# Two transformer layers with memory attention, spatial gating and gated FFNs

A Trainium2 kernel in Tile, and a series of changes to it. Each change is traced through the code, then its result is given.

`build` runs two transformer layers over 256 tokens of width 1024. Weights arrive as units, all but the first four through `Stream`: the sync queue loads up to `RAW_BUFS` raw tiles ahead, and `piece` splits each of these units into a high F32R part by `nc.scalar.copy` and a low part by `nc.vector.tensor_sub`. Most products are three PE passes over these parts, accumulated in PSUM tiles tagged `acc` and `mm` with four banks each. The scalar, vector and GPSIMD engines do softmax, layer norm and activations in SBUF tiles that share slots by tag. PE instructions keep the order of the code through `manual_schedule`, and the waits between engines follow from which tiles each instruction reads and writes.

## The inputs

The reference program's inputs, by name, type and shape:

~~~text
x: float32 [1, 256, 1024]
mem: float32 [1, 256, 1024]
a_w_in: float32 [1, 1024, 1792]
a_ln_v_g: float32 [1, 768]
a_ln_v_b: float32 [1, 768]
a_w_s: float32 [1, 12, 128, 128]
a_b_s: float32 [1, 12, 128]
b_w_in: float32 [1, 1024, 2560]
w_mem_kv: float32 [2, 1024, 512]
w_mix_out: float32 [2, 1024, 1024]
ln_mix_g: float32 [2, 1024]
ln_mix_b: float32 [2, 1024]
w_ffn_in: float32 [2, 1024, 5632]
w_ffn_out: float32 [2, 2816, 1024]
ln_ffn_g: float32 [2, 1024]
ln_ffn_b: float32 [2, 1024]
~~~

## The kernel

This version passes the check below.

~~~python
import numpy as np
import concourse.bass as bass
import concourse.tile as tile
from concourse import mybir
from concourse.masks import make_identity
F32 = mybir.dt.float32
F32R = mybir.dt.float32r
BF16 = mybir.dt.bfloat16
AF = mybir.ActivationFunctionType
ALU = mybir.AluOpType
AX = mybir.AxisListType
PSUM = bass.MemoryType.PSUM
P = 128
D = 1024
T = 256
KT = D // P
W_MIX = 768
W_MEM = 256
HD = 64
D_FF = 2816
PIECES = ((0, 512), (512, 1024))
LAST_PIECES = ((0, 512), (512, 768), (768, 1024))
PASSES = ((0, 0), (0, 1), (1, 0))
WARM = 30
RAW_BUFS = 3
SPLIT_BUFS = 5
NFF = D_FF // 256
ALPHA = 4.0 ** 0.25
EPS = 1e-5
NEG = -1e30
def weight_units():
    u = [(f"v{i}", 2 * W_MIX) for i in range(4)]
    u += [(n, 2048) for n in ("qm0", "u0", "u1", "u2", "km0", "vm0")]
    u += [(f"o0_{i}", 2048) for i in range(4)]
    u += [("km1", 2048), ("vm1", 2048)]
    u += ffn_units(0, 1)
    u += [(f"bv{i}", 2 * W_MIX) for i in range(4)]
    u += [("qm1", 2048)]
    u += [(f"qk{i}", 2048) for i in range(6)]
    u += [(f"o1_{i}", 2048) for i in range(4)]
    u += ffn_units(1, 1)
    return u
def ffn_units(l, ahead):
    u = []
    for c in range(NFF):
        u += [(f"g{l}_{c}", 2048), (f"f{l}_{c}", 2048)]
        if c >= ahead and c <= NFF - 3:
            u += [(f"w{l}_{c - ahead}", 2048)]
    u += [(f"w{l}_{c}", 2048) for c in range(NFF - 3, NFF)]
    return u
OFFS = {}
_o = 0
for _n, _c in weight_units():
    OFFS[_n] = (_o, _c)
    _o += P * _c
W_TOTAL = _o
class Stream:
    def __init__(self, nc, rawp, splp, wflat, split, first):
        self.nc, self.rawp, self.splp, self.wflat, self.split = nc, rawp, splp, wflat, split
        self.units = weight_units()
        self.names = [n for n, _ in self.units]
        self.raw, self.hl = {}, {}
        self.loaded = self.split_u = first
        self.pos = 0
        self.finished = set()
        self.oldest = 0
    def unit_ap(self, name):
        off, n = OFFS[name]
        return self.wflat[off:off + P * n].rearrange("(p n) -> p n", p=P)
    def load_ahead(self):
        while self.loaded < len(self.units) and self.loaded < self.split_u + RAW_BUFS:
            name, n = self.units[self.loaded]
            raw = self.rawp.tile([P, 2048], F32, tag="raw", name=f"raw_{name}")
            self.nc.sync.dma_start(raw[:, :n], self.unit_ap(name))
            self.raw[name] = raw
            self.loaded += 1
    def piece(self):
        if self.split_u >= len(self.units) or self.split_u >= self.oldest + SPLIT_BUFS:
            return False
        self.load_ahead()
        name, n = self.units[self.split_u]
        if self.pos == 0:
            self.hl[name] = self.splp.tile([P, 2, 2048], F32R, tag="spl", name=f"spl_{name}")
        step = 512 if n == 2048 else 768
        hl, raw, c = self.hl[name], self.raw[name], self.pos
        self.split(hl[:, 0, c:c + step], hl[:, 1, c:c + step], raw[:, c:c + step])
        self.pos += step
        if self.pos == n:
            self.pos = 0
            self.split_u += 1
            self.load_ahead()
        return True
    def get(self, name):
        i = self.names.index(name)
        while self.split_u <= i:
            assert self.piece(), name
        return self.hl[name]
    def done(self, name):
        self.finished.add(name)
        while self.oldest < len(self.names) and self.names[self.oldest] in self.finished:
            self.oldest += 1
def build(nc, tc, ins, out):
    ET = mybir.EngineType
    with (
        tc.tile_pool(name="const", bufs=1) as const,
        tc.tile_pool(name="raw", bufs=RAW_BUFS) as rawp,
        tc.tile_pool(name="spl", bufs=SPLIT_BUFS) as splp,
        tc.tile_pool(name="act", bufs=1) as actp,
        tc.tile_pool(name="small", bufs=8) as small,
        tc.tile_pool(name="ps", bufs=4, space=PSUM) as ps,
        tc.manual_schedule(engines={ET.PE}),
    ):
        def split(hi, lo, src):
            nc.scalar.copy(hi, src)
            nc.vector.tensor_sub(lo, src, hi.bitcast(F32))
        def acc_tile(name):
            return ps.tile([P, 512], F32, tag="acc", name=name)
        def mm_tile(name):
            return ps.tile([P, 512], F32, tag="mm", name=name)
        def work_tile(name):
            return actp.tile([P, 512], F32, tag="work", name=name, bufs=10)
        def sm(name, n=1):
            return small.tile([P, n], F32, tag=f"sm{n}", name=name, bufs=2 if n > 2 else 8)
        def bcast_row(row, n):
            return row.rearrange("(o n) -> o n", o=1).to_broadcast([P, n])
        def flat(s):
            return s.rearrange("p a b -> p (a b)") if len(s.shape) == 3 else s
        stream = Stream(nc, rawp, splp, ins["w"], split, first=4)
        def mm(o, lhsT, rhs, start, stop):
            nc.tensor.matmul(o, lhsT, rhs, start=start, stop=stop)
        va = [[acc_tile(f"va{tt}{h}") for h in range(2)] for tt in range(2)]
        xT = actp.tile([P, 2, KT, T], F32R, tag="xT", name="x0T")
        xraw = actp.tile([P, 2, D], F32, tag="gb", name="x0raw").rearrange("p a (k t) -> p (a k) t", t=T)
        warm = const.tile([P, P], BF16, name="warm")
        nc.vector.memset(warm, 0.0)
        mhalf = const.tile([P, 1], F32, name="mhalf")
        nc.vector.memset(mhalf, -0.5)
        wt = mm_tile("warmup")
        for i in range(WARM):
            nc.tensor.matmul(wt[:, :P], warm, warm, start=True, stop=True)
        ident = const.tile([P, P], F32, name="ident")
        make_identity(nc, ident)
        identb = const.tile([P, P], BF16, name="identb")
        nc.gpsimd.tensor_copy(identb, ident)
        maskb = const.tile([P, 3, P], BF16, name="maskb")
        nc.gpsimd.memset(maskb, 0.0)
        nc.gpsimd.affine_select(
            out=maskb, in_=maskb, compare_op=ALU.is_ge, fill=NEG, base=0,
            pattern=[[0, 3], [-1, P]], channel_multiplier=1)
        nc.gpsimd.memset(maskb[:, 1, :], 0.0)
        vws = []
        for i in range(4):
            raw = rawp.tile([P, 2048], F32, tag="raw", name=f"raw_v{i}")
            hl = splp.tile([P, 2, 2048], F32R, tag="spl", name=f"spl_v{i}")
            vws.append(hl)
            for k in range(2):
                kk = 2 * i + k
                nc.sync.dma_start(xraw[:, kk, :], ins["xT"][kk * P:(kk + 1) * P, :])
                nh = 2 if kk == 0 else 1
                cuts = [(k * W_MIX + h * W_MIX // nh, k * W_MIX + (h + 1) * W_MIX // nh) for h in range(nh)]
                for c0, c1 in cuts:
                    nc.sync.dma_start(raw[:, c0:c1], stream.unit_ap(f"v{i}")[:, c0:c1])
                split(xT[:, 0, kk, :], xT[:, 1, kk, :], xraw[:, kk, :])
                for c0, c1 in cuts:
                    split(hl[:, 0, c0:c1], hl[:, 1, c0:c1], raw[:, c0:c1])
                w = hl[:, :, :2 * W_MIX].rearrange("p s (k c) -> p s k c", k=2)
                for h in range(2):
                    for n, (a, b) in enumerate(PASSES):
                        for tt in range(2):
                            mm(va[tt][h][:, :384], xT[:, a, kk, tt * P:(tt + 1) * P], w[:, b, k, h * 384:(h + 1) * 384],
                               kk == 0 and n == 0, kk == KT - 1 and n == 2)
            stream.done(f"v{i}")
        def x_of(t):
            return lambda s, k: t[:, s, k, :]
        def ws_proj(pst, w, xs, cols=(0, 1)):
            wv = w.rearrange("p s (k c) -> p s k c", k=KT)
            for j in cols:
                for k in range(KT):
                    for n, (a, b) in enumerate(PASSES):
                        mm(pst[:, j % pst.shape[1], :], wv[:, a, k, j * P:(j + 1) * P], xs(b, k),
                           k == 0 and n == 0, k == KT - 1 and n == 2)
        def ts_pass(pst, xs, wsl, tt, first, last):
            for n, (a, b) in enumerate(PASSES):
                mm(pst, xs(a)[:, tt * P:(tt + 1) * P], wsl(b), first and n == 0, last and n == 2)
        class LayerNorm:
            def __init__(self, tt, xres, acc, nm):
                self.tt, self.r, self.acc, self.nm = tt, xres[tt], acc, nm
                self.stats = sm(f"st{nm}{tt}", 18)
                self.n = 0
            def piece(self, i):
                c0, c1 = PIECES[i]
                nc.vector.scalar_tensor_tensor(
                    self.r[:, c0:c1], self.r[:, c0:c1], ALPHA, self.acc[c0 // 512][:, c0 % 512:c0 % 512 + c1 - c0],
                    ALU.mult, ALU.add)
                self.sums(c0, c1)
            def sums(self, c0, c1):
                nc.vector.bn_stats(self.stats[:, 6 * self.n:6 * self.n + 6], self.r[:, c0:c1])
                self.n += 1
            def finish(self, gb, store=False):
                r, tt = self.r, self.tt
                mv = sm(f"mv{self.nm}{tt}", 2)
                nc.vector.bn_aggr(mv, self.stats[:, :6 * self.n])
                rs = sm(f"rs{self.nm}{tt}")
                nc.vector.tensor_scalar_add(rs, mv[:, 1:2], EPS)
                nc.gpsimd.tensor_tensor(rs, rs, mhalf, ALU.pow)
                for i, (c0, c1) in enumerate(LAST_PIECES if store else PIECES):
                    sl = slice(c0, c1)
                    nc.vector.scalar_tensor_tensor(r[:, sl], r[:, sl], mv[:, 0:1], gb[:, 0, sl], ALU.subtract, ALU.mult)
                    nc.vector.scalar_tensor_tensor(r[:, sl], r[:, sl], rs, gb[:, 1, sl], ALU.mult, ALU.add)
                    if store:
                        (nc.scalar if i % 2 else nc.sync).dma_start(out[tt * P:(tt + 1) * P, sl], r[:, sl])
        def transpose_x(tt, xres, xT_new, nm):
            for h in range(2):
                pt = mm_tile(f"pt{nm}{tt}{h}")
                for k in range(4):
                    nc.tensor.transpose(pt[:, k * P:(k + 1) * P], xres[tt][:, (4 * h + k) * P:(4 * h + k + 1) * P], ident)
                sl = slice(tt * P, (tt + 1) * P)
                split(xT_new[:, 0, 4 * h:4 * h + 4, sl], xT_new[:, 1, 4 * h:4 * h + 4, sl],
                      pt.rearrange("p (k t) -> p k t", k=4))
        def load_gb(l, which):
            t = actp.tile([P, 2, D], F32, tag="gb", name=f"gb{l}{which}")
            nc.sync.dma_start(t[:, 0, :], bcast_row(ins[f"ln_{which}_g"][l, :], D))
            nc.sync.dma_start(t[:, 1, :], bcast_row(ins[f"ln_{which}_b"][l, :], D))
            return t
        class Softmax:
            def __init__(self, s, parts, nm):
                self.p, self.parts = work_tile(f"p{nm}"), parts
                self.z = sm(f"z{nm}", 2)
                m = sm(f"m{nm}", 2)
                if len({hi - lo for lo, hi in parts}) == 1:
                    nc.vector.tensor_reduce(m, s.rearrange("p (n k) -> p n k", n=len(parts)), AX.X, ALU.max, negate=True)
                else:
                    for i, (lo, hi) in enumerate(parts):
                        nc.vector.tensor_reduce(m[:, i:i + 1], s[:, lo:hi], AX.X, ALU.max, negate=True)
                for i, (lo, hi) in enumerate(parts):
                    nc.scalar.activation(self.p[:, lo:hi], s[:, lo:hi], AF.Exp, bias=m[:, i:i + 1], accum_out=self.z[:, i:i + 1])
            def normalise(self):
                nc.vector.reciprocal(self.z, self.z)
                for i, (lo, hi) in enumerate(self.parts):
                    nc.vector.tensor_scalar_mul(self.p[:, lo:hi], self.p[:, lo:hi], self.z[:, i:i + 1])
        def mem_scores(qa, k, nm, psum_tile):
            ka, kl = k
            pr = []
            for h in range(4):
                c, par = h // 2, h % 2
                s = psum_tile[h](f"s{nm}{h}")
                for q in range(2):
                    score_mms(s[:, q * 256:(q + 1) * 256], qa[c][:, par, q * P:(q + 1) * P], ka[c][:, par, :], kl[:, c, :], par)
                pr.append(Softmax(s, [(0, 256), (256, 512)], f"{nm}{h}"))
            return pr
        def mem_transposes(pr, nm, hs=range(4)):
            pts = []
            for h in hs:
                t = mm_tile(f"ptm{nm}{h}")
                for q in range(2):
                    for k in range(2):
                        nc.tensor.transpose(t[:, k * 256 + q * P:k * 256 + (q + 1) * P],
                                            pr[h].p[:, q * 256 + k * P:q * 256 + (k + 1) * P], ident)
                sb = work_tile(f"pTm{nm}{h}")
                nc.scalar.copy(sb, t)
                pts.append(sb)
            return pts
        def mem_pv(pts, vm, mix, nm):
            for pair in range(2):
                o = mm_tile(f"pvm{nm}{pair}")
                for k in range(2):
                    for j in range(2):
                        h = 2 * pair + j
                        mm(o[HD * j:HD * j + HD, :T], vm[:, k, h * HD:(h + 1) * HD], pts[h][:, k * 256:(k + 1) * 256],
                           k == 0, k == 1)
                split(mix[6 + pair][:, 0, :], mix[6 + pair][:, 1, :], o[:, :T])
        def mem_v(name, memx):
            w = stream.get(name)
            wv = w.rearrange("p s (k c) -> p s k c", k=KT)
            t = mm_tile(f"p{name}").rearrange("p (t c) -> p t c", t=2)
            sb = actp.tile([P, 2, W_MEM], F32, tag="vm", name=f"s{name}")
            def part(tt):
                for k in range(KT):
                    ts_pass(t[:, tt, :], lambda a: memx(a, k), lambda b: wv[:, b, k, :], tt, k == 0, k == KT - 1)
                if tt == 1:
                    nc.scalar.copy(sb, t)
                    stream.done(name)
                return sb
            return part
        def rows(par):
            return slice(HD * par, HD * par + HD), slice(HD - HD * par, 2 * HD - HD * par)
        def stack_q(qa, t):
            for par in range(2):
                own, other = rows(par)
                nc.scalar.mul(qa(par)[own], t[own], 0.125)
                nc.vector.scalar_tensor_tensor(qa(par)[other], t[own], 0.125, qa(par)[own].bitcast(F32),
                                               ALU.mult, ALU.subtract)
        def stack_k(ka, kl, t):
            for par in range(2):
                own, other = rows(par)
                nc.scalar.copy(ka(par)[own], t[own])
                nc.scalar.copy(ka(par)[other], t[own])
                nc.vector.tensor_sub(kl[own], t[own], ka(par)[own].bitcast(F32))
        def score_mms(s, q, k, kl, par, start=True):
            own, _ = rows(par)
            mm(s, q, k, start, False)
            mm(s, q[own], kl[own], False, True)
        def proj_t(name, xs):
            t = mm_tile(f"h{name}").rearrange("p (j t) -> p j t", j=2)
            ws_proj(t, stream.get(name), xs)
            stream.done(name)
            return t
        def mem_q(name, xs):
            qa = [actp.tile([P, 2, T], F32R, tag=f"qm{c}", name=f"q{name}{c}") for c in range(2)]
            t = proj_t(name, xs)
            for c in range(2):
                stack_q(lambda par: qa[c][:, par, :], t[:, c, :])
            return qa
        def mem_k(name, memx):
            ka = [actp.tile([P, 2, T], F32R, tag=f"mix{6 + c}", name=f"k{name}{c}") for c in range(2)]
            kl = actp.tile([P, 2, T], F32R, tag="km", name=f"kl{name}")
            t = proj_t(name, memx)
            for c in range(2):
                stack_k(lambda par: ka[c][:, par, :], kl[:, c, :], t[:, c, :])
            return ka, kl
        def acc_mms(acc, lhs, rhs, first, last):
            for a in range(2):
                for b in range(2 - a):
                    for h in range(2):
                        mm(acc[h], lhs(a), rhs(b, h * 512, h * 512 + 512), first and a == 0 and b == 0, last and a == 1)
        def closing(acc, terms, ln):
            for p, (c0, c1) in enumerate(PIECES):
                for i, (lhs, rhs) in enumerate(terms):
                    for a in range(2):
                        for b in range(2 - a):
                            mm(acc[c0 // 512][:, c0 % 512:c0 % 512 + c1 - c0], lhs(a), rhs(b, c0, c1),
                               False, i == len(terms) - 1 and a == 1)
                ln.piece(p)
        class OutProj:
            def __init__(self, l, mix, nm):
                self.l, self.mix, self.nm = l, mix, nm
                self.acc = [[acc_tile(f"op{nm}{tt}{h}") for h in range(2)] for tt in range(2)]
            def term(self, tt, k):
                def rhs(b, c0, c1):
                    w = stream.get(f"o{self.l}_{k // 2}").rearrange("p s (k c) -> p s k c", k=2)
                    return w[:, b, k % 2, c0:c1]
                return lambda a: self.mix[k][:, a, tt * P:(tt + 1) * P], rhs
            def step(self, tt, ks, first=False):
                for i, k in enumerate(ks):
                    acc_mms(self.acc[tt], *self.term(tt, k), first and i == 0, False)
            def close(self, tt, ks, xres, gb):
                ln = LayerNorm(tt, xres, self.acc[tt], self.nm)
                closing(self.acc[tt], [self.term(tt, k) for k in ks], ln)
                if tt == 1:
                    for i in range(4):
                        stream.done(f"o{self.l}_{i}")
                ln.finish(gb)
        class Ffn:
            def __init__(self, l, xs, xres, nm):
                self.l, self.xs, self.xres, self.nm = l, xs, xres, nm
                self.hts, self.acc = {}, None
            def alloc(self):
                self.acc = [[acc_tile(f"fo{self.nm}{tt}{h}") for h in range(2)] for tt in range(2)]
            def ht_tile(self, c):
                if c not in self.hts:
                    self.hts[c] = actp.tile([P, 2, 512], F32R, tag="hm", name=f"ht{self.nm}{c}", bufs=4).rearrange(
                        "p s (k t) -> p s k t", k=2)
                return self.hts[c]
            def chunk_in(self, c):
                l, nm = self.l, self.nm
                pg = mm_tile(f"pg{nm}{c}").rearrange("p (j t) -> p j t", j=2)
                ws_proj(pg, stream.get(f"g{l}_{c}"), self.xs)
                stream.done(f"g{l}_{c}")
                sg = work_tile(f"sg{nm}{c}")
                nc.scalar.activation(sg, flat(pg), AF.Silu)
                pu = mm_tile(f"pu{nm}{c}").rearrange("p (j t) -> p j t", j=2)
                ws_proj(pu, stream.get(f"f{l}_{c}"), self.xs)
                stream.done(f"f{l}_{c}")
                nc.vector.tensor_mul(sg, sg, flat(pu))
                ht = self.ht_tile(c)
                src = sg.rearrange("p (k t) -> p k t", k=2)
                split(ht[:, 0], ht[:, 1], src)
            def chunk_in_tm(self, c, tt, pt, part):
                name = f"{'gf'[part]}{self.l}_{c}"
                w = stream.get(name).rearrange("p s (k c) -> p s k c", k=KT)
                for k in range(KT):
                    ts_pass(pt[:, part * 256:part * 256 + 256], lambda a: self.xs(a, k), lambda b: w[:, b, k, :], tt,
                            k == 0, k == KT - 1)
                if tt == 1:
                    stream.done(name)
                if part == 0:
                    return None
                sg = work_tile(f"sg{self.nm}{c}{tt}")
                nc.scalar.activation(sg[:, :256], pt[:, :256], AF.Silu)
                nc.vector.tensor_mul(sg[:, :256], sg[:, :256], pt[:, 256:512])
                def finish():
                    ht = self.ht_tile(c)
                    tp = mm_tile(f"tp{self.nm}{c}{tt}")
                    for k in range(2):
                        nc.tensor.transpose(tp[:, k * P:(k + 1) * P], sg[:, k * P:(k + 1) * P], ident)
                    sl = slice(tt * P, (tt + 1) * P)
                    split(ht[:, 0, :, sl], ht[:, 1, :, sl], tp[:, :2 * P].rearrange("p (k t) -> p k t", k=2))
                return finish
            def term(self, c, k, tt):
                def rhs(b, c0, c1):
                    w = stream.get(f"w{self.l}_{c}").rearrange("p s (k c) -> p s k c", k=2)
                    return w[:, b, k, c0:c1]
                return lambda a: self.hts[c][:, a, k, tt * P:(tt + 1) * P], rhs
            def chunk_out(self, c, last=False):
                for tt in range(2):
                    for k in range(2):
                        acc_mms(self.acc[tt], *self.term(c, k, tt), c == 0 and k == 0, last and tt == 1 and k == 1)
                stream.done(f"w{self.l}_{c}")
            def end_tile(self, tt, mid=None):
                for c in range(NFF - 3, NFF - 1):
                    for k in range(2):
                        acc_mms(self.acc[tt], *self.term(c, k, tt), False, False)
                    if tt == 1:
                        stream.done(f"w{self.l}_{c}")
                if mid:
                    mid()
                ln = LayerNorm(tt, self.xres, self.acc[tt], self.nm)
                closing(self.acc[tt], [self.term(NFF - 1, k, tt) for k in range(2)], ln)
                if tt == 1:
                    stream.done(f"w{self.l}_{NFF - 1}")
                return ln
            def last_tile(self, tt):
                ln = LayerNorm(tt, self.xres, self.acc[tt], self.nm)
                for h, (c0, c1) in enumerate(PIECES):
                    nc.vector.scalar_tensor_tensor(ln.r[:, c0:c1], ln.r[:, c0:c1], ALPHA, self.acc[tt][h], ALU.mult, ALU.add)
                terms = [self.term(c, k, tt) for c in range(NFF - 3, NFF) for k in range(2)]
                for c0, c1 in LAST_PIECES:
                    t = mm_tile(f"last{c0}")[:, :c1 - c0]
                    for i, (lhs, rhs) in enumerate(terms):
                        for n, (a, b) in enumerate(PASSES):
                            mm(t, lhs(a), rhs(b, c0, c1), i == 0 and n == 0, i == len(terms) - 1 and n == 2)
                    nc.vector.tensor_add(ln.r[:, c0:c1], ln.r[:, c0:c1], t)
                    ln.sums(c0, c1)
                return ln
        xs = x_of(xT)
        memT = []
        def memx(s, k):
            return memT[k // 2][:, s, k % 2, :]
        stream.get("qm0")
        gv = actp.tile([P, 2, D], F32, tag="gb", name="gv")[:, :, :W_MIX]
        nc.sync.dma_start(gv[:, 0, :], bcast_row(ins["a_ln_v_g"][0, :], W_MIX))
        nc.sync.dma_start(gv[:, 1, :], bcast_row(ins["a_ln_v_b"][0, :], W_MIX))
        mraws = []
        for i in range(4):
            mraw = work_tile(f"mraw{i}")
            nc.sync.dma_start(mraw.rearrange("p (k t) -> p k t", k=2),
                              ins["memT"][2 * i * P:(2 * i + 2) * P, :].rearrange("(k p) t -> p k t", p=P))
            mraws.append(mraw)
        wsT = actp.tile([P, 2, D], F32, tag="xres", name="wsT").rearrange("p a c -> p (a c)")[:, :12 * P]
        wsT = wsT.rearrange("p (g t) -> p g t", g=12)
        nc.sync.dma_start(wsT, ins["wsT"])
        nc.gpsimd.affine_select(
            out=wsT, in_=wsT, compare_op=ALU.is_ge, fill=0.0, base=0,
            pattern=[[0, 12], [1, P]], channel_multiplier=-1)
        bsB = actp.tile([P, 6, P], F32, tag="bsB", name="bsB")
        for j in range(2):
            nc.sync.dma_start(bsB[j * HD:(j + 1) * HD, :, :], ins["bs"][j:j + 1, :, :].to_broadcast([HD, 6, P]))
        qm = mem_q("qm0", xs)
        vn = actp.tile([P, 2, W_MIX], F32, tag="vbig", name="vn")
        stv = [sm(f"stv{tt}", 18)[:, :12] for tt in range(2)]
        for h in range(2):
            for tt in range(2):
                sl = slice(h * 384, (h + 1) * 384)
                nc.scalar.activation(vn[:, tt, sl], va[tt][h][:, :384], AF.Gelu_apprx_tanh)
                nc.vector.bn_stats(stv[tt][:, 6 * h:6 * h + 6], vn[:, tt, sl])
        uT = []
        for i in range(3):
            pu = mm_tile(f"pu{i}").rearrange("p (j t) -> p j t", j=2)
            ws_proj(pu, stream.get(f"u{i}"), xs)
            stream.done(f"u{i}")
            uT.append(work_tile(f"uT{i}"))
            nc.scalar.activation(uT[i], flat(pu), AF.Gelu_apprx_tanh)
        for j in range(4):
            t = actp.tile([P, 2, 512], F32R, tag="hm", name=f"memT{j}", bufs=4)
            split(t[:, 0, :], t[:, 1, :], mraws[j])
            memT.append(t.rearrange("p s (k t) -> p s k t", k=2))
        km = mem_k("km0", memx)
        for tt in range(2):
            mv = sm(f"mvv{tt}", 2)
            nc.vector.bn_aggr(mv, stv[tt])
            rs = sm(f"rsv{tt}")
            nc.vector.tensor_scalar_add(rs, mv[:, 1:2], EPS)
            nc.gpsimd.tensor_tensor(rs, rs, mhalf, ALU.pow)
            nc.vector.scalar_tensor_tensor(vn[:, tt, :], vn[:, tt, :], mv[:, 0:1], gv[:, 0, :], ALU.subtract, ALU.mult)
            nc.vector.scalar_tensor_tensor(vn[:, tt, :], vn[:, tt, :], rs, gv[:, 1, :], ALU.mult, ALU.add)
        mix = [actp.tile([P, 2, T], F32R, tag=f"mix{k}", name=f"mix0_{k}") for k in range(6)]
        for jj in range(3):
            sv = acc_tile(f"sv{jj}").rearrange("p (j c t) -> p j c t", j=2, c=2)
            for j in range(2):
                for c in range(2):
                    for g2 in range(2):
                        g = 2 * (2 * jj + j) + g2
                        mm(sv[g2 * HD:(g2 + 1) * HD, j, c, :], vn[:, c, g * HD:(g + 1) * HD], wsT[:, g, :], True, True)
            wk = work_tile(f"gt{jj}").rearrange("p (j c t) -> p j c t", j=2, c=2)
            bias = bsB[:, 2 * jj:2 * jj + 2, :].rearrange("p (j o) t -> p j o t", o=1).to_broadcast([P, 2, 2, P])
            nc.vector.tensor_add(wk, sv, bias)
            wf = wk.rearrange("p j c t -> p (j c t)")
            nc.vector.tensor_mul(wf, wf, uT[jj])
            for j in range(2):
                split(mix[2 * jj + j][:, 0, :], mix[2 * jj + j][:, 1, :], wf[:, j * T:(j + 1) * T])
        vm_part = mem_v("vm0", memx)
        vm = vm_part(0)
        pr = mem_scores(qm, km, "m0", (acc_tile, acc_tile, mm_tile, mm_tile))
        mix += [actp.tile([P, 2, T], F32R, tag=f"mix{k}", name=f"mix0_{k}") for k in range(6, KT)]
        vm_part(1)
        for p in pr:
            p.normalise()
        op = OutProj(0, mix, "a")
        op.step(0, [0, 1], first=True)
        xr = actp.tile([P, 2, D], F32, tag="xres", name="xres")
        xres = [xr[:, tt, :] for tt in range(2)]
        for tt in range(2):
            nc.sync.dma_start(xres[tt], ins["x"][tt * P:(tt + 1) * P, :])
        gb = load_gb(0, "mix")
        op.step(0, [2, 3, 4])
        pts = mem_transposes(pr, "0")
        op.step(0, [5])
        mem_pv(pts, vm, mix, "0")
        op.step(1, [0], first=True)
        op.close(0, [6, 7], xres, gb)
        x1T = actp.tile([P, 2, KT, T], F32R, tag="xT", name="x1T")
        op.step(1, range(1, 6))
        op.close(1, [6, 7], xres, gb)
        transpose_x(0, xres, x1T, "a")
        km1 = mem_k("km1", memx)
        vm_part = mem_v("vm1", memx)
        vm1 = vm_part(0)
        transpose_x(1, xres, x1T, "a")
        vm_part(1)
        ffn = Ffn(0, x_of(x1T), xres, "f")
        for c in range(NFF):
            ffn.chunk_in(c)
            if c == 1:
                ffn.alloc()
            if c == 4:
                gb = load_gb(0, "ffn")
            if 1 <= c <= NFF - 3:
                ffn.chunk_out(c - 1)
        x2T = actp.tile([P, 2, KT, T], F32R, tag="xT", name="x2T")
        ffn.end_tile(0).finish(gb)
        ffn.end_tile(1, lambda: transpose_x(0, xres, x2T, "b")).finish(gb)
        xs = x_of(x2T)
        vt = actp.tile([P, 2, W_MIX], F32, tag="vbig", name="vt")
        for tt in range(2):
            acc = [acc_tile(f"bv{tt}{h}") for h in range(2)]
            for k in range(KT):
                if tt == 0 and k == 7:
                    transpose_x(1, xres, x2T, "b")
                w = stream.get(f"bv{k // 2}")[:, :, :2 * W_MIX].rearrange("p s (k c) -> p s k c", k=2)
                for h in range(2):
                    ts_pass(acc[h][:, :384], lambda a: xs(a, k), lambda b: w[:, b, k % 2, h * 384:(h + 1) * 384], tt,
                            k == 0, k == KT - 1)
                if tt == 1 and k % 2:
                    stream.done(f"bv{k // 2}")
            for h in range(2):
                (nc.scalar.copy if h else nc.vector.tensor_copy)(vt[:, tt, h * 384:(h + 1) * 384], acc[h][:, :384])
        qm = mem_q("qm1", xs)
        mix = [actp.tile([P, 2, T], F32R, tag=f"mix{k}", name=f"mix1_{k}") for k in range(6)]
        qks, prs, pTs = {}, {}, {}
        def qk_half(hp, j):
            t = (acc_tile if j else mm_tile)(f"qk{hp}{j}")[:, :T].rearrange("p (j t) -> p j t", j=1)
            ws_proj(t, stream.get(f"qk{hp}"), xs, (j,))
            t = t[:, 0, :]
            if j == 0:
                st = actp.tile([P, 2, 512], F32R, tag="hm", name=f"qks{hp}", bufs=4).rearrange("p a (b t) -> p a b t", b=2)
                kl = actp.tile([P, 2, T], F32R, tag="km", name=f"kl{hp}")[:, 0, :]
                qks[hp] = st, kl
                stack_q(lambda par: st[:, 0, par, :], t)
            else:
                stream.done(f"qk{hp}")
                st, kl = qks[hp]
                stack_k(lambda par: st[:, 1, par, :], kl, t)
        def scores(hp):
            st, kl = qks[hp]
            ss = []
            for par in range(2):
                s = acc_tile(f"s{hp}{par}")
                own, _ = rows(par)
                q, k = st[:, 0, par, :], st[:, 1, par, :]
                mm(s[:, :384], identb, maskb.rearrange("p a b -> p (a b)"), True, False)
                mm(s[:, 0:128], q[:, 0:128], k[:, 0:128], False, False)
                mm(s[:, 0:128], q[own, 0:128], kl[own, 0:128], False, False)
                mm(s[:, 128:384], q[:, 128:256], k, False, False)
                mm(s[:, 128:384], q[own, 128:256], kl[own], False, True)
                ss.append(s)
            return [Softmax(s, [(0, 128), (128, 384)], f"b{hp}{j}") for j, s in enumerate(ss)]
        def att_t(hp):
            pts = []
            for j in range(2):
                t = mm_tile(f"pt{hp}{j}")
                for c in range(3):
                    nc.tensor.transpose(t[:, c * P:(c + 1) * P], prs[hp][j].p[:, c * P:(c + 1) * P], ident)
                sb = work_tile(f"pT{hp}{j}")
                nc.scalar.copy(sb[:, :384], t[:, :384])
                pts.append(sb)
            return pts
        def att_pv(hp):
            o = mm_tile(f"pv{hp}")
            for j in range(2):
                h = 2 * hp + j
                rows = slice(j * HD, (j + 1) * HD)
                mm(o[rows, 0:256], vt[:, 0, h * HD:(h + 1) * HD], pTs[hp][j][:, 0:256], True, False)
                mm(o[rows, 128:256], vt[:, 1, h * HD:(h + 1) * HD], pTs[hp][j][:, 256:384], False, True)
            split(mix[hp][:, 0, :], mix[hp][:, 1, :], o[:, :256])
        pts = []
        for i in range(6):
            qk_half(i, 0)
            if i in (1, 2):
                for p in pr_mem[2 * i - 2:2 * i]:
                    p.normalise()
            if i >= 2:
                pTs[i - 2] = att_t(i - 2)
            if i >= 1:
                prs[i - 1] = scores(i - 1)
                for p in prs[i - 1]:
                    p.normalise()
            qk_half(i, 1)
            if i == 0:
                pr_mem = mem_scores(qm, km1, "m1", (acc_tile, acc_tile, mm_tile, mm_tile))
                mix += [actp.tile([P, 2, T], F32R, tag=f"mix{k}", name=f"mix1_{k}") for k in range(6, KT)]
            if i >= 2:
                att_pv(i - 2)
            if i in (1, 2):
                pts += mem_transposes(pr_mem, "1", (2 * i - 2, 2 * i - 1))
            if i == 2:
                gb = load_gb(1, "mix")
            if i == 3:
                mem_pv(pts, vm1, mix, "1")
        op = OutProj(1, mix, "c")
        op.step(0, [6, 7], first=True)
        pTs[4] = att_t(4)
        prs[5] = scores(5)
        for p in prs[5]:
            p.normalise()
        op.step(0, [0])
        att_pv(4)
        op.step(0, [1])
        pTs[5] = att_t(5)
        op.step(0, [2])
        att_pv(5)
        op.step(1, [6], first=True)
        op.step(0, [3])
        op.close(0, [4, 5], xres, gb)
        op.step(1, [7, 0, 1, 2, 3])
        x3T = actp.tile([P, 2, KT, T], F32R, tag="xT", name="x3T")
        transpose_x(0, xres, x3T, "c")
        op.close(1, [4, 5], xres, gb)
        ffn = Ffn(1, x_of(x3T), xres, "g")
        pt = {}
        fin = []
        def tm(c, tt, part):
            if part == 0:
                pt[c, tt] = mm_tile(f"tm{c}{tt}")
            f = ffn.chunk_in_tm(c, tt, pt[c, tt], part)
            if f:
                fin.append(f)
        tm(0, 0, 0)
        tm(0, 0, 1)
        tm(1, 0, 0)
        transpose_x(1, xres, x3T, "c")
        tm(1, 0, 1)
        tm(0, 1, 0)
        fin.pop(0)()
        tm(0, 1, 1)
        fin.pop(0)()
        tm(1, 1, 0)
        fin.pop(0)()
        tm(1, 1, 1)
        ffn.alloc()
        ffn.chunk_out(0)
        fin.pop(0)()
        for c in range(2, NFF):
            ffn.chunk_in(c)
            if c == 4:
                gb = load_gb(1, "ffn")
            if c <= NFF - 3:
                ffn.chunk_out(c - 1, last=(c == NFF - 3))
        ffn.end_tile(0).finish(gb, store=True)
        ffn.last_tile(1).finish(gb, store=True)
def _cols(w, k0, k1, c0, c1):
    n = k1 - k0
    return w[k0 * P:k1 * P, c0:c1].reshape(n, P, c1 - c0).transpose(1, 0, 2).reshape(P, -1)
def _pack(inp):
    a, b = inp["a_w_in"][0], inp["b_w_in"][0]
    kv, wo, fi, fo = inp["w_mem_kv"], inp["w_mix_out"], inp["w_ffn_in"], inp["w_ffn_out"]
    blk = {}
    for i in range(4):
        blk[f"v{i}"] = _cols(a, 2 * i, 2 * i + 2, W_MIX, 2 * W_MIX)
        blk[f"bv{i}"] = _cols(b, 2 * i, 2 * i + 2, 2 * W_MIX, 3 * W_MIX)
    blk["qm0"] = _cols(a, 0, KT, 2 * W_MIX, 2 * W_MIX + W_MEM)
    blk["qm1"] = _cols(b, 0, KT, 3 * W_MIX, 3 * W_MIX + W_MEM)
    for i in range(3):
        blk[f"u{i}"] = _cols(a, 0, KT, 256 * i, 256 * i + 256)
    for l in range(2):
        blk[f"km{l}"] = _cols(kv[l], 0, KT, 0, W_MEM)
        blk[f"vm{l}"] = _cols(kv[l], 0, KT, W_MEM, 2 * W_MEM)
        for i in range(4):
            blk[f"o{l}_{i}"] = _cols(wo[l], 2 * i, 2 * i + 2, 0, D)
        for c in range(NFF):
            blk[f"g{l}_{c}"] = _cols(fi[l], 0, KT, 256 * c, 256 * c + 256)
            blk[f"f{l}_{c}"] = _cols(fi[l], 0, KT, D_FF + 256 * c, D_FF + 256 * c + 256)
            blk[f"w{l}_{c}"] = _cols(fo[l], 2 * c, 2 * c + 2, 0, D)
    for i in range(6):
        q = b[:, 128 * i:128 * i + 128]
        k = b[:, W_MIX + 128 * i:W_MIX + 128 * i + 128]
        blk[f"qk{i}"] = _cols(np.concatenate([q, k], axis=1), 0, KT, 0, 256)
    flat = np.concatenate([blk[n].reshape(-1) for n, _ in weight_units()])
    return {
        "w": flat,
        "x": np.ascontiguousarray(inp["x"][0]),
        "xT": np.ascontiguousarray(inp["x"][0].T),
        "memT": np.ascontiguousarray(inp["mem"][0].T),
        "wsT": np.ascontiguousarray(inp["a_w_s"][0].transpose(2, 0, 1)),
        "bs": np.ascontiguousarray(inp["a_b_s"][0].reshape(6, 2, P).transpose(1, 0, 2)),
        "a_ln_v_g": inp["a_ln_v_g"], "a_ln_v_b": inp["a_ln_v_b"],
        "ln_mix_g": inp["ln_mix_g"], "ln_mix_b": inp["ln_mix_b"],
        "ln_ffn_g": inp["ln_ffn_g"], "ln_ffn_b": inp["ln_ffn_b"],
    }
def kernel(**inputs):
    import concourse.bacc as bacc
    from concourse.bass_utils import run_bass_kernel_spmd
    inp = {k: np.ascontiguousarray(np.asarray(v)) for k, v in inputs.items()}
    arrays = _pack(inp)
    nc = bacc.Bacc("TRN2", target_bir_lowering=False, num_devices=1)
    aps = {}
    feed = {}
    for n, a in arrays.items():
        feed[f"in_{n}"] = a
        aps[n] = nc.dram_tensor(f"in_{n}", a.shape, mybir.dt.from_np(a.dtype), kind="ExternalInput").ap()
    out = nc.dram_tensor("out_0", (T, D), F32, kind="ExternalOutput").ap()
    with tile.TileContext(nc) as tc:
        build(nc, tc, aps, out)
    r = run_bass_kernel_spmd(nc, [feed], core_ids=[0])
    return r.results[0]["out_0"].reshape(1, T, D)
~~~

## The check

Each version is built for the chip and then run in the instruction-level simulator with its race detector on. The run must end, and the outputs must be finite and agree with the reference within bounds. A version can fail by a data race (a PSUM bank conflict among them), a semaphore race, a deadlock, NaN or inf, wrong values, a read of memory that it has not written, or a refusal by the build. The simulator fills memory that was never written with NaN and refuses most reads of bytes that still belong to an earlier tile. Tile gives a tile its slot at its first write; tiles of one tag take their slots in the order in which the code first writes them, while other ready work may be reordered; a deadlock over slots is found when the kernel is built.

## Change 1, to the kernel above

~~~diff
--- before.py
+++ after.py
@@ -209,8 +209,8 @@
                     nc.vector.scalar_tensor_tensor(r[:, sl], r[:, sl], rs, gb[:, 1, sl], ALU.mult, ALU.add)
                     if store:
                         (nc.scalar if i % 2 else nc.sync).dma_start(out[tt * P:(tt + 1) * P, sl], r[:, sl])
-        def transpose_x(tt, xres, xT_new, nm):
-            for h in range(2):
+        def transpose_x(tt, xres, xT_new, nm, hs=(0, 1)):
+            for h in hs:
                 pt = mm_tile(f"pt{nm}{tt}{h}")
                 for k in range(4):
                     nc.tensor.transpose(pt[:, k * P:(k + 1) * P], xres[tt][:, (4 * h + k) * P:(4 * h + k + 1) * P], ident)
@@ -545,7 +545,9 @@
             acc = [acc_tile(f"bv{tt}{h}") for h in range(2)]
             for k in range(KT):
                 if tt == 0 and k == 7:
-                    transpose_x(1, xres, x2T, "b")
+                    transpose_x(1, xres, x2T, "b", (0,))
+                if tt == 1 and k == 0:
+                    transpose_x(1, xres, x2T, "b", (1,))
                 w = stream.get(f"bv{k // 2}")[:, :, :2 * W_MIX].rearrange("p s (k c) -> p s k c", k=2)
                 for h in range(2):
                     ts_pass(acc[h][:, :384], lambda a: xs(a, k), lambda b: w[:, b, k % 2, h * 384:(h + 1) * 384], tt,
@@ -602,27 +604,27 @@
                 mm(o[rows, 0:256], vt[:, 0, h * HD:(h + 1) * HD], pTs[hp][j][:, 0:256], True, False)
                 mm(o[rows, 128:256], vt[:, 1, h * HD:(h + 1) * HD], pTs[hp][j][:, 256:384], False, True)
             split(mix[hp][:, 0, :], mix[hp][:, 1, :], o[:, :256])
-        pts = []
         for i in range(6):
             qk_half(i, 0)
-            if i in (1, 2):
-                for p in pr_mem[2 * i - 2:2 * i]:
-                    p.normalise()
             if i >= 2:
                 pTs[i - 2] = att_t(i - 2)
             if i >= 1:
                 prs[i - 1] = scores(i - 1)
-                for p in prs[i - 1]:
+            if i == 1:
+                for p in pr_mem:
                     p.normalise()
+            for p in prs.get(i - 1, []):
+                p.normalise()
             qk_half(i, 1)
             if i == 0:
                 pr_mem = mem_scores(qm, km1, "m1", (acc_tile, acc_tile, mm_tile, mm_tile))
                 mix += [actp.tile([P, 2, T], F32R, tag=f"mix{k}", name=f"mix1_{k}") for k in range(6, KT)]
+            if i == 1:
+                pts = mem_transposes(pr_mem, "1", (0, 1))
             if i >= 2:
                 att_pv(i - 2)
-            if i in (1, 2):
-                pts += mem_transposes(pr_mem, "1", (2 * i - 2, 2 * i - 1))
             if i == 2:
+                pts += mem_transposes(pr_mem, "1", (2, 3))
                 gb = load_gb(1, "mix")
             if i == 3:
                 mem_pv(pts, vm1, mix, "1")
~~~

The change lets `transpose_x` do chosen halves, moves the second half of one `x2T` transpose to the start of the `tt == 1` pass, and normalises all of `pr_mem` after `scores(0)`. Two things are to be checked: whether the `sm2` slots that `scores(0)` needs can come free before `pr_mem` is normalised, and whether both halves of `x2T` are written before any matmul reads them.

Tag `sm2` has 8 slots, from `bufs=2 if n > 2 else 8`. At `i == 0` the four `Softmax` objects of `mem_scores` first write 4 `m` and 4 `z` tiles. Each `m` is last read as `bias=m[:, i:i + 1]` of its exponentials, while each `z` is kept for `normalise`. Four slots therefore return once the exponentials are done, and `scores(0)` first writes exactly four tiles, two `m` and two `z`: 4 + 4 = 8. No step of `scores(0)` needs `pr_mem` normalised. All four members are then normalised once, at `i == 1`, ahead of both `mem_transposes` calls.

The call at `tt == 0 and k == 7` writes k 0 to 3 of columns 128:256, while the `tt == 0` passes read columns 0:128. The call at `tt == 1 and k == 0` writes k 4 to 7 and stands before the first `ts_pass` of that tile, which reaches k = 4 four trips later. The matmuls read what `split` writes, so they wait for it, and `mem_q("qm1", xs)` follows both calls.

Verdict: it passes the check.

Result: the version passed the check.

## Change 2, to the kernel above

~~~diff
--- before.py
+++ after.py
@@ -120,7 +120,7 @@
         def work_tile(name):
             return actp.tile([P, 512], F32, tag="work", name=name, bufs=10)
         def sm(name, n=1):
-            return small.tile([P, n], F32, tag=f"sm{n}", name=name, bufs=2 if n > 2 else 8)
+            return small.tile([P, n], F32, tag=f"sm{n}", name=name)
         def bcast_row(row, n):
             return row.rearrange("(o n) -> o n", o=1).to_broadcast([P, n])
         def flat(s):
~~~

The change drops the `bufs` argument from `sm`, so every tag of the `small` pool takes the pool's default of 8 slots, `sm18` included. Two things are to be checked: whether all the SBUF pools together still fit in a partition with 8 `sm18` slots, and whether each `stats` and `stv` tile keeps its slot until `bn_aggr` has read it.

Each SBUF slot is padded to 32 bytes per partition. With 8 slots, `sm1` (4 bytes) and `sm2` (8 bytes) take 256 each, and `sm18` (72 bytes, padded to 96) takes 768, so `small` asks for 1280 bytes. `raw` takes 3 × 8192 = 24576, `spl` 5 × 16384 = 81920, `const` 256 + 32 + 512 + 256 + 768 = 1824. In `act`, `work` takes 20480; `xT`, `hm` and the eight `mix` tags 16384 each; `gb` and `xres` 8192 each; `vbig` 6144; the two `qm` tags 4096; `bsB` 3072; `km` and `vm` 2048 each: 103424.

The Trainium skill's page "SBUF — State Buffer" gives 224 KiB less 16 KiB of descriptor scratch, 212992 bytes. The four other pools take 211744, so no more than 1248 remain for `small`, the last SBUF pool opened.

A `stats` or `stv` tile holds its slot through `bn_aggr`, its last reader, and 8 slots only loosen that. But 1280 bytes do not go into 1248, so the pool cannot be placed.

Verdict: the build refuses it.

Result: the version was refused by the build.

~~~text
ValueError: Not enough space for pool "small" with 1.25 kb per partition, max_allocated=0 in MemoryType.SB. There was 1.0625 kb per partition left
  Pool allocated at kernel.py:109
  line 732, in kernel: build(nc, tc, aps, out)
  line 105, in build: tc.tile_pool(name="const", bufs=1) as const,
~~~

## Change 3, on top of change 1

~~~diff
--- before.py
+++ after.py
@@ -81,7 +81,7 @@
         name, n = self.units[self.split_u]
         if self.pos == 0:
             self.hl[name] = self.splp.tile([P, 2, 2048], F32R, tag="spl", name=f"spl_{name}")
-        step = 512 if n == 2048 else 768
+        step = 512
         hl, raw, c = self.hl[name], self.raw[name], self.pos
         self.split(hl[:, 0, c:c + step], hl[:, 1, c:c + step], raw[:, c:c + step])
         self.pos += step
@@ -203,9 +203,10 @@
                 rs = sm(f"rs{self.nm}{tt}")
                 nc.vector.tensor_scalar_add(rs, mv[:, 1:2], EPS)
                 nc.gpsimd.tensor_tensor(rs, rs, mhalf, ALU.pow)
+                for sl in (slice(0, 512), slice(512, 1024)):
+                    nc.vector.scalar_tensor_tensor(r[:, sl], r[:, sl], mv[:, 0:1], gb[:, 0, sl], ALU.subtract, ALU.mult)
                 for i, (c0, c1) in enumerate(LAST_PIECES if store else PIECES):
                     sl = slice(c0, c1)
-                    nc.vector.scalar_tensor_tensor(r[:, sl], r[:, sl], mv[:, 0:1], gb[:, 0, sl], ALU.subtract, ALU.mult)
                     nc.vector.scalar_tensor_tensor(r[:, sl], r[:, sl], rs, gb[:, 1, sl], ALU.mult, ALU.add)
                     if store:
                         (nc.scalar if i % 2 else nc.sync).dma_start(out[tt * P:(tt + 1) * P, sl], r[:, sl])
@@ -545,9 +546,7 @@
             acc = [acc_tile(f"bv{tt}{h}") for h in range(2)]
             for k in range(KT):
                 if tt == 0 and k == 7:
-                    transpose_x(1, xres, x2T, "b", (0,))
-                if tt == 1 and k == 0:
-                    transpose_x(1, xres, x2T, "b", (1,))
+                    transpose_x(1, xres, x2T, "b")
                 w = stream.get(f"bv{k // 2}")[:, :, :2 * W_MIX].rearrange("p s (k c) -> p s k c", k=2)
                 for h in range(2):
                     ts_pass(acc[h][:, :384], lambda a: xs(a, k), lambda b: w[:, b, k % 2, h * 384:(h + 1) * 384], tt,
@@ -593,7 +592,7 @@
                 for c in range(3):
                     nc.tensor.transpose(t[:, c * P:(c + 1) * P], prs[hp][j].p[:, c * P:(c + 1) * P], ident)
                 sb = work_tile(f"pT{hp}{j}")
-                nc.scalar.copy(sb[:, :384], t[:, :384])
+                (nc.scalar.copy if j else nc.vector.tensor_copy)(sb[:, :384], t[:, :384])
                 pts.append(sb)
             return pts
         def att_pv(hp):
~~~

The change splits weights in steps of 512, runs both mean-subtracting passes in `finish` before the `rs` passes, rejoins the `x2T` transpose, and copies half of `att_t` on the vector engine. Two things are to be checked: whether every column of `r` gets its `gb[:, 0]` pass before its `rs` pass and store, and whether the `work` tiles in `att_t` get slots without a circular wait.

In `finish` the slices 0:512 and 512:1024 cover all 1024 columns of `r` and are issued first. The `rs` passes then go over `PIECES` or `LAST_PIECES`; the last two ranges of `LAST_PIECES`, 512:768 and 768:1024, lie inside the second slice. Each `rs` pass reads columns a mean pass wrote, and each `dma_start` reads the slice its `rs` pass wrote, so these dependences order all three for every column.

Tag `work` has 10 slots. When `att_t(0)` starts, 6 are held: two `p` of `pr_mem`, two of `scores(0)`, two outputs of `mem_transposes`. It adds 2, making 8, and its transposes release 2. `scores(1)` adds 2, `att_pv(0)` releases 2, and the pattern repeats until `mem_pv` releases four more. Each copy waits for its own three transposes and for a slot that these counts leave free, whichever engine runs it, so no circle forms.

Steps of 512 divide 1536 into 3 and 2048 into 4. `transpose_x(1, xres, x2T, "b")` takes the default `(0, 1)` at `tt == 0`, before any read of columns 128:256.

Verdict: it passes the check.

Result: the version passed the check.

## Change 4, on top of change 1

~~~diff
--- before.py
+++ after.py
@@ -81,7 +81,7 @@
         name, n = self.units[self.split_u]
         if self.pos == 0:
             self.hl[name] = self.splp.tile([P, 2, 2048], F32R, tag="spl", name=f"spl_{name}")
-        step = 512 if n == 2048 else 768
+        step = 512
         hl, raw, c = self.hl[name], self.raw[name], self.pos
         self.split(hl[:, 0, c:c + step], hl[:, 1, c:c + step], raw[:, c:c + step])
         self.pos += step
@@ -593,7 +593,7 @@
                 for c in range(3):
                     nc.tensor.transpose(t[:, c * P:(c + 1) * P], prs[hp][j].p[:, c * P:(c + 1) * P], ident)
                 sb = work_tile(f"pT{hp}{j}")
-                nc.scalar.copy(sb[:, :384], t[:, :384])
+                (nc.scalar.copy if j else nc.vector.tensor_copy)(sb[:, :384], t[:, :384])
                 pts.append(sb)
             return pts
         def att_pv(hp):
~~~

The change splits every streamed weight unit in steps of 512 and moves the `j == 0` copy in `att_t` from the scalar to the vector engine. Two things are to be checked: whether `pos` in `piece` reaches `n` exactly for units of 1536 and 2048 columns, and whether the `work` tiles that `att_t` writes from two engines get slots without a circular wait.

`Stream` starts with `first=4`, so `piece` handles `qm0` and everything after it. Those units have 2048 columns, except `bv0` to `bv3` with `2 * W_MIX` = 1536. With `step = 512`, `pos` takes the values 512, 1024, 1536 and, for the larger units, 2048. It meets `if self.pos == n:` exactly after 3 or 4 pieces, never running past the columns the load wrote. `get` returns only after `split_u` has passed the unit, so all pieces are issued before its matmuls.

`work` has 10 slots, given in the order of first writes. Before `att_t(0)`, 6 are live: two `p` of `pr_mem`, two of `scores(0)`, two from `mem_transposes`. The two `sb` tiles make 8. Their inputs are released by transposes that stand earlier on the PE than `scores(1)`, whose two tiles again make 8, and `att_pv(0)` releases the `sb` pair.

The `j == 0` copy on the vector engine and the `j == 1` copy on the scalar engine each wait for three transposes already issued, so neither waits on a later tile.

Verdict: it passes the check.

Result: the version passed the check.

## Change 5, on top of change 4

~~~diff
--- before.py
+++ after.py
@@ -120,7 +120,7 @@
         def work_tile(name):
             return actp.tile([P, 512], F32, tag="work", name=name, bufs=10)
         def sm(name, n=1):
-            return small.tile([P, n], F32, tag=f"sm{n}", name=name, bufs=2 if n > 2 else 8)
+            return small.tile([P, n], F32, tag=f"sm{n}", name=name)
         def bcast_row(row, n):
             return row.rearrange("(o n) -> o n", o=1).to_broadcast([P, n])
         def flat(s):
@@ -203,9 +203,10 @@
                 rs = sm(f"rs{self.nm}{tt}")
                 nc.vector.tensor_scalar_add(rs, mv[:, 1:2], EPS)
                 nc.gpsimd.tensor_tensor(rs, rs, mhalf, ALU.pow)
+                for sl in (slice(0, 512), slice(512, 1024)):
+                    nc.vector.scalar_tensor_tensor(r[:, sl], r[:, sl], mv[:, 0:1], gb[:, 0, sl], ALU.subtract, ALU.mult)
                 for i, (c0, c1) in enumerate(LAST_PIECES if store else PIECES):
                     sl = slice(c0, c1)
-                    nc.vector.scalar_tensor_tensor(r[:, sl], r[:, sl], mv[:, 0:1], gb[:, 0, sl], ALU.subtract, ALU.mult)
                     nc.vector.scalar_tensor_tensor(r[:, sl], r[:, sl], rs, gb[:, 1, sl], ALU.mult, ALU.add)
                     if store:
                         (nc.scalar if i % 2 else nc.sync).dma_start(out[tt * P:(tt + 1) * P, sl], r[:, sl])
@@ -457,7 +458,7 @@
             nc.sync.dma_start(bsB[j * HD:(j + 1) * HD, :, :], ins["bs"][j:j + 1, :, :].to_broadcast([HD, 6, P]))
         qm = mem_q("qm0", xs)
         vn = actp.tile([P, 2, W_MIX], F32, tag="vbig", name="vn")
-        stv = [sm(f"stv{tt}", 18)[:, :12] for tt in range(2)]
+        stv = [sm(f"stv{tt}", 12) for tt in range(2)]
         for h in range(2):
             for tt in range(2):
                 sl = slice(h * 384, (h + 1) * 384)
~~~

The change gives every `sm` tag the pool's default of 8 slots, allocates `stv` as 12-column tiles, and runs both mean-subtracting passes in `finish` before the `rs` passes. Two things are to be checked: whether every column of `r` gets its `gb[:, 0]` pass before its `rs` pass, and whether all SBUF pools still fit with 8 slots each for `sm18` and `sm12`.

The first loop in `finish` takes slices 0:512 and 512:1024, all 1024 columns of `r`, with `gb[:, 0, sl]`. The `rs` loop follows in the code, and each of its ranges lies inside one of these slices. An `rs` pass reads what a mean pass wrote, so it waits for it; this place holds.

Slots are padded to 32 bytes per partition. With the default of 8, `sm1` and `sm2` take 256 bytes each, `sm18` (72, padded to 96) takes 768, and the new `sm12` (48, padded to 64) takes 512: 1792 bytes for `small`.

The other SBUF pools take 24576 for `raw`, 81920 for `spl`, 1824 for `const` and 103424 for `act`, of which `work` is 20480 and `xT`, `hm` and the `mix` tags 16384 each. That is 211744. The Trainium skill's "SBUF — State Buffer" leaves 208 KiB, 212992 bytes, after the descriptor scratch, so no more than 1248 remain. `small`, opened last of the SBUF pools, needs 1792 and cannot be placed.

Verdict: the build refuses it.

Result: the version was refused by the build.

~~~text
ValueError: Not enough space for pool "small" with 1.75 kb per partition, max_allocated=0 in MemoryType.SB. There was 1.0625 kb per partition left
  Pool allocated at kernel.py:109
  line 735, in kernel: build(nc, tc, aps, out)
  line 105, in build: tc.tile_pool(name="const", bufs=1) as const,
~~~

## Change 6, on top of change 4

~~~diff
--- before.py
+++ after.py
@@ -203,9 +203,10 @@
                 rs = sm(f"rs{self.nm}{tt}")
                 nc.vector.tensor_scalar_add(rs, mv[:, 1:2], EPS)
                 nc.gpsimd.tensor_tensor(rs, rs, mhalf, ALU.pow)
+                for sl in (slice(0, 512), slice(512, 1024)):
+                    nc.vector.scalar_tensor_tensor(r[:, sl], r[:, sl], mv[:, 0:1], gb[:, 0, sl], ALU.subtract, ALU.mult)
                 for i, (c0, c1) in enumerate(LAST_PIECES if store else PIECES):
                     sl = slice(c0, c1)
-                    nc.vector.scalar_tensor_tensor(r[:, sl], r[:, sl], mv[:, 0:1], gb[:, 0, sl], ALU.subtract, ALU.mult)
                     nc.vector.scalar_tensor_tensor(r[:, sl], r[:, sl], rs, gb[:, 1, sl], ALU.mult, ALU.add)
                     if store:
                         (nc.scalar if i % 2 else nc.sync).dma_start(out[tt * P:(tt + 1) * P, sl], r[:, sl])
@@ -457,7 +458,7 @@
             nc.sync.dma_start(bsB[j * HD:(j + 1) * HD, :, :], ins["bs"][j:j + 1, :, :].to_broadcast([HD, 6, P]))
         qm = mem_q("qm0", xs)
         vn = actp.tile([P, 2, W_MIX], F32, tag="vbig", name="vn")
-        stv = [sm(f"stv{tt}", 18)[:, :12] for tt in range(2)]
+        stv = [sm(f"stv{tt}", 12) for tt in range(2)]
         for h in range(2):
             for tt in range(2):
                 sl = slice(h * 384, (h + 1) * 384)
~~~

The change allocates `stv` as 12-column tiles under their own tag `sm12`, and runs both mean-subtracting passes in `finish` before the `rs` passes. Two things are to be checked: whether the SBUF pools still fit with the two added `sm12` slots, and whether every column of `r` gets its `gb[:, 0]` pass before its `rs` pass and its store.

`sm` keeps `bufs=2 if n > 2 else 8`. Padded to 32 bytes per partition, `sm1` and `sm2` take 8 × 32 = 256 each, `sm18` 2 × 96 = 192, and the new `sm12`, 48 bytes padded to 64, takes 2 × 64 = 128: 832 bytes for `small`. `raw` takes 24576, `spl` 81920, `const` 1824 and `act` 103424, together 211744. Of the 212992 bytes that the Trainium skill's "SBUF — State Buffer" leaves beside the descriptor scratch, at most 1248 remain, and 832, only 128 more than the 704 that `small` took before, goes into that with up to 416 over.

The two `stv` tiles have one slot each. `bn_stats` fills columns 0:6 and 6:12 for `h` 0 and 1, so `bn_aggr(mv, stv[tt])` reads 12 written columns.

In `finish` the slices 0:512 and 512:1024 apply `gb[:, 0, sl]` to all 1024 columns first. Each range of `PIECES` or `LAST_PIECES` lies inside one slice, so its `rs` pass reads columns a mean pass wrote and waits for it. Each `dma_start` reads the slice that its own `rs` pass has just written.

Verdict: it passes the check.

Result: the version passed the check.
